# A change to a kernel

A Trainium2 kernel in Tile. Each change is traced through the code before it is run; then its result is given, and at the end why.

## The inputs

From the reference program:

~~~python
D_MODEL = 2048
BATCH = 1
SEQ = 256
DEPTH = 1
N_MIXERS = 3
EPS = 1e-6
GLA_HEADS = 4
GLA_DK = D_MODEL // 2
GLA_DV = D_MODEL
GLA_HK = GLA_DK // GLA_HEADS
GLA_HV = GLA_DV // GLA_HEADS
GLA_RANK = 16
GLA_TAU = 16.0
GLA_CHUNK = 64
GLA_IN = 2 * GLA_DK + 2 * GLA_DV + GLA_RANK
POOL_WINDOWS = (2, 4, 8, 16)
POOL_GROUPS = 4
POOL_GW = D_MODEL // POOL_GROUPS
DIFF_HEADS = 8
DIFF_HD = D_MODEL // DIFF_HEADS // 2
DIFF_VD = 2 * DIFF_HD
Q_BLOCK = 128
REL_BUCKETS = 32
REL_MAX_DIST = 128
FFN_HIDDEN = ((8 * D_MODEL + 3 * 256 - 1) // (3 * 256)) * 256
N_GLA = (DEPTH + 2) // N_MIXERS
N_POOL = (DEPTH + 1) // N_MIXERS
N_DIFF = DEPTH // N_MIXERS
D_HEAD = 128
NSA_HEADS = 8
NSA_KV_GROUPS = 2
NSA_Q_PER_KV = NSA_HEADS // NSA_KV_GROUPS
SB_HEADS = 8
MIX_WIDTH = (NSA_HEADS + SB_HEADS) * D_HEAD
NSA_KV_WIDTH = NSA_KV_GROUPS * D_HEAD
IN_WIDTHS = (NSA_HEADS * D_HEAD,) + (NSA_KV_WIDTH,) * 6 + (NSA_HEADS * 3,) + (SB_HEADS * D_HEAD,) * 3
IN_COLS = sum(IN_WIDTHS)
def setup_inputs(seed=0):
    out = dict(first_inputs(seed))
    for name, value in second_inputs(seed + 1).items():
        if name != "x":
            out[name + "_2"] = value
    return out
def setup_inputs(seed=0):
    import zlib
    import numpy as np
    out = dict(_drawn_inputs(seed))
    spreads = {}
    factors = {'gla_b_a': 3.096,
     'gla_g_norm': 5.999,
     't5_table_2': 3.016,
     'norm_mix_2': 5.576,
     'cmp_pos_k_2': 8.0,
     'cmp_pos_v_2': 8.0,
     'norm_mem_q_2': 8.0,
     'norm_mem_kv_2': 8.0,
     'norm_ffn_2': 58.432,
     'norm_final_2': 7.708}
    for name, (base, spread) in spreads.items():
        noise = np.random.default_rng([zlib.crc32(name.encode()), seed]).standard_normal(out[name].shape)
        drawn = base * np.exp(spread * noise) if base else spread * noise
        out[name] = __import__('jax').numpy.asarray(drawn.astype(out[name].dtype))
    for name, factor in factors.items():
        out[name] = (out[name] * factor).astype(out[name].dtype)
    return out
~~~

## The kernel

This version passes the check below. Parts that the changes do not touch are left out, as marked.

~~~python
import math
from contextlib import ExitStack
import numpy as np
import concourse.bass as bass
import concourse.tile as tile
from concourse import mybir
F32 = mybir.dt.float32
F32R = mybir.dt.float32r
U32 = mybir.dt.uint32
U8 = mybir.dt.uint8
AF = mybir.ActivationFunctionType
ALU = mybir.AluOpType
PSUM = bass.MemoryType.PSUM
DRAM = bass.MemoryType.DRAM
P = 128
T = 256
D = 2048
KT = D // P
EPS = 1e-6
FF = 5632
FCH = 4
FJ = FF // P // FCH
NEG = -1e30
LEVELS = (64, 32, 16, 8, 4, 2, 1)
N_SPILL = 56
LAG = 4
PER = 3
def weight_order(a):
    r = []
    def add(srcs, w=2048, pool=0):
        for n, s in enumerate(srcs):
            r.append((s, w, bool(pool) and n % pool == pool - 1))
    def rows(t, lo, hi):
        return [t[n] for n in range(lo, hi)]
    add([a["w_alr"]], KT * 16)
    add(rows(a["w_qk"], 0, 16))
    for h in range(4):
        add([a["w_v"][h, g] for g in range(4)])
    add(rows(a["w_r"], 0, 16))
    add(rows(a["w_go"], 0, 16))
    for c in range(FCH):
        add(rows(a["w_gu"], 2 * FJ * c, 2 * FJ * (c + 1)))
        add([a["w_dn"][c, n] for n in range(16)], FJ * P)
    add(rows(a["w_in2"], 0, 16))
    for c in range(2):
        add([a["w_in2v"][c, g] for g in range(4)])
    add(rows(a["w_in2"], 24, 32))
    add([a["w_in2v"][2, g] for g in range(4)])
    add([a["w_gate"]], KT * 24)
    add(rows(a["w_in2"], 16, 24))
    add(rows(a["w_mk"], 0, 4))
    add(rows(a["w_out2"], 0, 16))
    add(rows(a["w_mq"], 0, 4))
    add([a["w_mv"][g] for g in range(4)])
    add(rows(a["w_mo"], 0, 4))
    add(rows(a["w_pq"], 0, 16), pool=2)
    add(rows(a["peer_u"], 0, N_SPILL), pool=4)
    n = N_SPILL // 4
    for c in range(32 - n):
        add(rows(a["peer_u"], 4 * (n + c), 4 * (n + c) + 4))
        if c < n:
            add([a["peer_v"][c, d] for d in range(4)])
        add([a["peer_v"][n + c, d] for d in range(4)])
    for c in range(32 - n, n):
        add([a["peer_v"][c, d] for d in range(4)])
    return r
def build(tc, a, out, dbg=None):
# ... lines 68 to 70 left out
    with es:
        cp = es.enter_context(tc.tile_pool(name="consts", bufs=1))
        wp = es.enter_context(tc.tile_pool(name="weights", bufs=1))
        pl = es.enter_context(tc.tile_pool(name="ps_lin", bufs=4, space=PSUM))
        pa = es.enter_context(tc.tile_pool(name="ps_att", bufs=4, space=PSUM))
        dp = es.enter_context(tc.tile_pool(name="scratch", bufs=1, space=DRAM))
        last_pe = [None]
        def pin(ins):
            if last_pe[0] is not None:
                tc.add_manual_dep(ins.ins, last_pe[0], mybir.DependencyInfo(
                    mybir.DependencyClass.NoSync, mybir.DependencyReason.DATA), reason="order")
            last_pe[0] = ins.ins.name
        def mm(ps, l, r, start=True, stop=True, **kw):
            pin(nc.tensor.matmul(ps, l, r, start=start, stop=stop, **kw))
        def transpose(ps, src):
            pin(nc.tensor.transpose(ps, src, ident[:src.shape[0], :src.shape[0]]))
        def mm3(ps, lh, ll, rh, rl, start, stop):
            mm(ps, lh, rh, start, False)
            mm(ps, lh, rl, False, False)
            mm(ps, ll, rh, False, stop)
        fillers = []
        def pump(n=1):
            while n > 0 and fillers:
                try:
                    next(fillers[0])
                    n -= 1
                except StopIteration:
                    fillers.pop(0)
        def together(*gens):
            gens = list(gens)
            while gens:
                for g in list(gens):
                    try:
                        next(g)
                    except StopIteration:
                        gens.remove(g)
                yield
        def drain():
            while fillers:
                pump()
        def ctile(name, shape, dt=F32, src=None):
            t = cp.tile(list(shape), dt, name=name, tag=name)
            if src is not None:
                nc.sync.dma_start(t, src)
            return t
        x = ctile("x", [P, KT, T])
        gains = ctile("gains", [P, 7, KT], src=a["gains"])
        xh = ctile("xh", [P, KT, T], F32R)
        xl = ctile("xl", [P, KT, T], F32R)
# ... lines 120 to 122 left out
        ones = ctile("ones", [P, P])
# ... lines 124 to 128 left out
        rstd = ctile("rstd", [P, T])
        rcol = ctile("rcol", [P, 2])
        acc = ctile("acc", [P, 2, T])
        def split(h, l, src, eng=None):
            nc.scalar.activation(h, src, AF.Copy)
            (eng or nc.vector).tensor_tensor(l, src, h.bitcast(F32), ALU.subtract)
        order = weight_order(a)
        st = dict(next=0, ext=None, nr=2, nw=2, held=[])
        raw_free, w_free, ready = [0, 1], [0, 1], []
        def buffers(pool, nr=2, nw=2):
            st.update(ext=pool, nr=nr, nw=nw)
            for free, n in ((raw_free, nr), (w_free, nw)):
                free[:] = [i for i in free if i < n]
            for free, n, busy in ((raw_free, nr, []), (w_free, nw, [r[3] for r in ready] + st["held"])):
                free += [i for i in range(n) if i not in free and i not in busy]
        def wtile(tag, i, dt=F32):
            pool = wp if i < 2 else st["ext"]
            return pool.tile([P, 2048], dt, name=tag, tag=f"{tag}{i}", bufs=1)
        def raw_tile():
            i = raw_free.pop(0)
            raw_free.append(i)
            return wtile("wr", i)
        def load_ahead(most=99):
            while w_free and st["next"] < len(order) and most > 0:
                most -= 1
                src, w, pool = order[st["next"]]
                st["next"] += 1
                raw = raw_tile()
                nc.sync.dma_start(raw[:, :w], src)
                i = w_free.pop(0)
                h, l = wtile("wh", i, F32R), wtile("wl", i, F32R)
                split(h[:, :w], l[:, :w], raw[:, :w], nc.gpsimd if pool else None)
                ready.append((w, h, l, i))
        def weight(kt, n, hold=False):
            if not hold:
                w_free.extend(i for i in st["held"] if i < st["nw"])
                st["held"] = []
            load_ahead()
            w, h, l, i = ready.pop(0)
            st["held"].append(i)
            assert w == kt * n, (w, kt, n)
            v = lambda t: t[:, :w].rearrange("p (k n) -> p k n", n=n)
            return v(h), v(l)
        def lin(pairs, ah, al, evac, kt=KT, late=(), hook=None, rate=0):
            for j in range(pairs):
                ps = pl.tile([P, 2, T], F32, name="lin", tag="lin")
                if j == 0 and late:
                    ws = [weight(kt, P), weight(kt, P, hold=True)]
                    early = [k for k in range(kt) if k not in late]
                    for ks_ in (early, late):
                        for i, (wh, wl) in enumerate(ws):
                            for k in ks_:
                                first, end = i == 0 and k == early[0], k == late[-1]
                                mm(ps[:, i], wh[:, k], ah[:, k], first, False, skip_group_check=True)
                                mm(ps[:, i], wh[:, k], al[:, k], False, False, skip_group_check=True)
                                mm(ps[:, i], wl[:, k], ah[:, k], False, end, skip_group_check=True)
                else:
                    for i in range(2):
                        wh, wl = weight(kt, P)
                        for k in range(kt):
                            mm3(ps[:, i], wh[:, k], wl[:, k], ah[:, k], al[:, k], k == 0, k == kt - 1)
                        if i == 0:
                            pump(rate)
                if hook and j == 0:
                    hook()
                evac(j, ps)
                pump(rate)
        def lin_tok(ah, al, evac, rate=0):
            ps = [pl.tile([P, 512], F32, name="lin", tag="lin") for _ in range(2)]
# ... lines 198 to 209 left out
        def att():
            return pa.tile([P, 512], F32, name="att", tag="att")
        def feed(gi, j, src=None, h=None, l=None):
            src = x[:, 2 * j:2 * j + 2] if src is None else src
            h, l = (xh, xl) if h is None else (h, l)
            for i in range(2):
                k = 2 * j + i
                g = gains[:, gi, k:k + 1]
                nc.scalar.activation(h[:, k], src[:, i], AF.Copy, scale=g)
                nc.vector.scalar_tensor_tensor(l[:, k], src[:, i], g, h[:, k].bitcast(F32), ALU.mult, ALU.subtract)
            square(j, src)
        def square(j, src):
            if j == 0:
                nc.scalar.activation(acc, src, AF.Square)
            else:
                sq = cp.tile([P, 2, T], F32, name="sq", tag="sq", bufs=2)
                nc.scalar.activation(sq, src, AF.Square)
                nc.gpsimd.tensor_tensor(acc, acc, sq, ALU.add)
        def root(dst, ps, scale=1.0):
            t = cp.tile([P, T], F32, name="rt", tag="rt")[:, :ps.shape[1]]
            nc.scalar.activation(t, ps, AF.Sqrt, bias=eps, scale=scale)
            nc.vector.reciprocal(dst, t)
        def rms(cols=None, dst=None):
            ps = att()
            for i in range(2):
                mm(ps[:, :T], ones, acc[:, i], i == 0, i == 1)
            root(rstd if dst is None else dst, ps[:, :T])
            if cols is not None:
                ps = att()
                for tt in range(2):
                    for i in range(2):
                        mm(ps[:, tt:tt + 1], acc[:, i, tt * P:tt * P + P], ones[:, 0:1], i == 0, i == 1)
                root(cols, ps[:, 0:2])
        def rstd_b(n):
            return rstd[:, None, :].to_broadcast([P, n, T])
        def residual(gi=None):
            def evac(j, ps):
                xs = x[:, 2 * j:2 * j + 2]
                nc.vector.tensor_tensor(xs, ps, xs, ALU.add)
                if gi is not None:
                    feed(gi, j)
            return evac
        def show(name, t):
            if name in dbg:
                nc.sync.dma_start(dbg[name], t)
        with ExitStack() as e1:
            g0 = e1.enter_context(tc.tile_pool(name="gla0", bufs=1))
# ... lines 257 to 265 left out
            S0 = g0.tile([P, 4, T], F32, name="S0")
            S1 = g0.tile([P, 4, P], F32, name="S1")
            R = g0.tile([P, KT, T], F32, name="R")
            V, O, RH = {}, {}, {}
            def vtile():
                return g0.tile([P, 2, 512], F32, name="V", tag="V", bufs=5)
            with ExitStack() as e2:
                g1 = e2.enter_context(tc.tile_pool(name="gla1", bufs=1))
                masks = g1.tile([P, 8, P], U8, name="masks")
                E = lambda: g1.tile([P, 8, T], F32, name="E", tag="lv", bufs=2)
# ... lines 276 to 278 left out
                reset = g1.tile([P, T], F32, name="reset")
# ... lines 280 to 283 left out
                qT = g1.tile([P, 8, T], F32, name="qT")
                kT = g1.tile([P, 8, T], F32, name="kT")
                bT = g1.tile([P, 8, T], F32, name="bT")
                alr = g1.tile([16, T], F32, name="alr")
                ps = pl.tile([P, 2, T], F32, name="lin", tag="lin")
# ... lines 289 to 292 left out
                def first():
                    rms(cols=rcol)
                    nc.vector.tensor_tensor(alr, alr_ps[:16, 0], rstd[:16], ALU.mult)
                def decay():
                    z, y = bT, E()
                    for j in range(4):
                        ps = pa.tile([P, 2, T], F32, name="att", tag="att")
# ... lines 300 to 312 left out
                def scores(hf, lt, rt, mask):
                    sl = slice(hf * P, hf * P + P)
                    ps = pa.tile([P, 4, P], F32, name="att", tag="att")
                    for h in range(4):
                        for i in range(2):
                            mm(ps[:, h], lt[:, 2 * h + i, sl], rt[:, 2 * h + i, sl], i == 0, i == 1)
                    dst = S0[:, :, 0:P] if hf == 0 else S1[:, :, :]
                    mb = mask[:, None, :].to_broadcast([P, 4, P])
                    if lt is kT:
                        nc.vector.tensor_tensor(dst, ps, mb, ALU.mult)
                    else:
                        nc.vector.copy_predicated(dst, mb, ps)
                def level(hh):
                    W = E()
# ... lines 327 to 339 left out
                def level_halves():
                    b64 = bT.rearrange("p d (c j) -> p d c j", j=64)
                    W = E()
                    w64 = W.rearrange("p d (c j) -> p d c j", j=64)
                    last = b64[:, :, :, 63]
                    l01 = g1.tile([P, 8, 1], F32, name="l01")
# ... lines 346 to 356 left out
                def score_steps():
                    W = level_halves()
# ... lines 359 to 363 left out
                    ps = pa.tile([P, 4, P], F32, name="att", tag="att")
# ... lines 365 to 369 left out
                    for li in range(len(LEVELS)):
                        W = nxt
# ... lines 372 to 376 left out
                def out_steps():
                    for h in range(4):
                        o = O[h] = vtile().rearrange("p a (b t) -> p (a b) t", t=T)
                        osq = cp.tile([P, 2, T], F32, name="sq", tag="sq", bufs=2)
                        for j in range(2):
                            ps = pa.tile([P, 2, T], F32, name="att", tag="att")
# ... lines 383 to 389 left out
                            else:
                                s = cp.tile([P, 2, T], F32, name="sq", tag="sq", bufs=2)
# ... lines 392 to 397 left out
                        rh = RH[h] = g0.tile([P, T], F32, name="rh", tag="rh", bufs=2)
# ... lines 399 to 401 left out
                def evac_q(j, ps):
                    nc.vector.scalar_tensor_tensor(qT[:, 2 * j:2 * j + 2], ps, 1.0 / 16.0, rstd_b(2), ALU.mult, ALU.mult)
                def evac_k(j, ps):
                    nc.vector.tensor_tensor(kT[:, 2 * j:2 * j + 2], ps, rstd_b(2), ALU.mult)
# ... lines 406 to 413 left out
                    def evac_v(tt, ps, v=V[h]):
                        nc.vector.tensor_scalar(v[:, tt], ps, rcol[:, tt:tt + 1], None, ALU.mult)
                    lin_tok(xh, xl, evac_v, rate=1)
                rt = [0]
                def evac_r(j, ps):
                    t = R[:, 2 * j:2 * j + 2]
                    nc.vector.tensor_tensor(t, ps, rstd_b(2), ALU.mult)
                    nc.scalar.activation(t, t, AF.Silu)
# ... lines 422 to 425 left out
            g2 = e1.enter_context(tc.tile_pool(name="gla2", bufs=1))
            yh = g2.tile([P, KT, T], F32R, name="yh")
            yl = g2.tile([P, KT, T], F32R, name="yl")
            done = [0]
            def ready_pairs():
                while done[0] // 2 in RH and rt[0] > done[0]:
                    j = done[0]
                    y = g2.tile([P, 2, T], F32, name="y", tag="y", bufs=2)
                    for i in range(2):
                        k = 2 * j + i
                        nc.vector.scalar_tensor_tensor(y[:, i], R[:, k], g_norm[:, k % 4:k % 4 + 1],
                                                       O[j // 2][:, k % 4], ALU.mult, ALU.mult)
                    split(yh[:, 2 * j:2 * j + 2], yl[:, 2 * j:2 * j + 2], y)
                    done[0] += 1
# ... lines 440 to 450 left out
        with ExitStack() as e1:
            fp = e1.enter_context(tc.tile_pool(name="ffn", bufs=2))
            buffers(fp, 3, 3)
            for c in range(FCH):
                hh_ = fp.tile([P, FJ, T], F32R, name="hh", tag="hh")
                hl_ = fp.tile([P, FJ, T], F32R, name="hl", tag="hl")
                def evac_gu(j, ps):
                    gu = fp.tile([P, 2, T], F32, name="gu", tag="gu")
                    nc.vector.tensor_tensor(gu, ps, rstd_b(2), ALU.mult)
                    sg = fp.tile([P, T], F32, name="sg", tag="sg")
                    nc.scalar.activation(sg, gu[:, 0], AF.Silu)
                    hv = fp.tile([P, T], F32, name="hv", tag="hv")
                    nc.gpsimd.tensor_tensor(hv, sg, gu[:, 1], ALU.mult)
                    split(hh_[:, j], hl_[:, j], hv)
# ... lines 465 to 471 left out
        SC = P ** -0.5
        mkv = ExitStack()
        mk = mkv.enter_context(tc.tile_pool(name="memkv", bufs=1))
        memK = mk.tile([P, 4, T], F32, name="memK")
        mrstd = mk.tile([P, T], F32, name="mrstd")
        mrcol = mk.tile([P, 2], F32, name="mrcol")
        with ExitStack() as e1:
            m0 = e1.enter_context(tc.tile_pool(name="mix0", bufs=1))
            oh = m0.tile([P, 16, T], F32R, name="oh")
            ol = m0.tile([P, 16, T], F32R, name="ol")
            qn = m0.tile([P, 8, T], F32, name="qn")
            kvn = m0.tile([P, 8, T], F32, name="kvn")
            vn = m0.tile([P, 2, 512], F32, name="vn")
            gt = m0.tile([P, 2, 8, 3], F32, name="gt")
            kc = m0.tile([P, 30], F32, name="kc")
            vc = m0.tile([15, 2, P], F32, name="vc")
            cw2 = m0.tile([P, 2, P], F32, name="cw2")
            nc.sync.dma_start(cw2, a["cmp_w2"])
            pos = m0.tile([P, 2, 32], F32, name="pos")
            nc.sync.dma_start(pos, a["cmp_pos"])
            blk = m0.tile([P, 32, 30], F32, name="blk")
            skew = dp.tile([P, 8 * 384], F32, name="skew")
            with ExitStack() as e2:
                b0 = e2.enter_context(tc.tile_pool(name="sbq", bufs=1))
                e3 = e2.enter_context(ExitStack())
                bp = e3.enter_context(tc.tile_pool(name="bias", bufs=1))
                oneh = bp.tile([33, 384], F32, name="oneh")
                nc.sync.dma_start(oneh, a["onehot"])
                tab = bp.tile([33, 8], F32, name="tab")
                nc.gpsimd.memset(tab, NEG)
                nc.sync.dma_start(tab[0:32], a["t5"])
                def bias_steps():
                    for h in range(8):
                        tb = bp.tile([33, P], F32, name="tb", tag="tb", bufs=2)
                        nc.vector.tensor_copy(tb, tab[:, h:h + 1].to_broadcast([33, P]))
                        ps = att()
                        mm(ps[:, 0:384], tb, oneh)
                        sg = bp.tile([P, 384], F32, name="sg", tag="sg", bufs=2)
                        nc.scalar.activation(sg, ps[:, 0:384], AF.Copy)
                        nc.sync.dma_start(skew[:, h * 384:h * 384 + 384], sg)
                        yield
                sp_ = None
                def scaled(dst, o=0):
                    def evac(j, ps):
                        nc.vector.scalar_tensor_tensor(dst[:, 2 * (j + o):2 * (j + o) + 2], ps, SC, rstd_b(2), ALU.mult, ALU.mult)
                    return evac
                def plain(dst, o=0):
                    def evac(j, ps):
                        nc.vector.tensor_tensor(dst[:, 2 * (j + o):2 * (j + o) + 2], ps, rstd_b(2), ALU.mult)
                    return evac
                def tok(dst, off):
                    def evac(tt, ps):
                        nc.vector.tensor_scalar(dst[:, tt, off:off + 512], ps, rcol[:, tt:tt + 1], None, ALU.mult)
                    return evac
                qs = b0.tile([P, 8, T], F32, name="qs")
                ks = b0.tile([P, 8, T], F32, name="ks")
                vs = b0.tile([P, 2, 1024], F32, name="vs")
                lin(1, xh, xl, scaled(qs), hook=lambda: rms(cols=rcol))
                fillers.append(bias_steps())
                lin(3, xh, xl, scaled(qs, 1), rate=1)
                lin(4, xh, xl, plain(ks), rate=1)
# ... lines 533 to 536 left out
                sp_ = e2.enter_context(tc.tile_pool(name="sb", bufs=2))
                tri = sp_.tile([P, 2, P], F32, name="tri", bufs=1)
                nc.sync.dma_start(tri, a["tri"])
                sbm = sp_.tile([P, 2, 384], F32, name="sbm", bufs=1)
                nc.sync.dma_start(sbm, a["sbm"])
                Z, S, Wt = {}, {}, {}
                def sb_z(h):
                    ps = Z[h] = att()
                    mm(ps[:, 0:T], ks[:, h, 0:P], qs[:, h], True, False, skip_group_check=True)
                    mm(ps[:, T:384], ks[:, h, P:T], qs[:, h, P:T], False, False, skip_group_check=True)
                    l = sp_.tile([P, 384], F32, name="l", tag="l")
                    nc.scalar.activation(l, ps[:, 0:384], AF.Abs)
                    nc.scalar.activation(l, l, AF.Exp, scale=-1.0)
                    nc.scalar.activation(l, l, AF.Ln, bias=one)
                    s = S[h] = sp_.tile([P, 384], F32, name="s", tag="s")
                    nc.vector.scalar_tensor_tensor(s, ps[:, 0:384], 0.0, l, ALU.max, ALU.add)
                    nc.vector.tensor_tensor(s, s, sbm[:, 0], ALU.mult)
                def sb_w(h):
                    ps, s = Z[h], S[h]
                    mm(ps[:, 0:T], tri[:, 0], s[:, 0:T], False, False, skip_group_check=True)
                    mm(ps[:, T:384], tri[:, 0], s[:, T:384], False, True, skip_group_check=True)
                    mm(ps[:, P:T], tri[:, 1], s[:, T:384], False, True, skip_group_check=True)
                    w = Wt[h] = sp_.tile([P, 384], F32, name="w", tag="w")
                    nc.vector.scalar_tensor_tensor(w, ps[:, 0:384], 0.0, sbm[:, 1], ALU.min, ALU.add)
                    nc.scalar.activation(w, w, AF.Exp)
                def sb_o(h):
                    w = Wt[h]
                    po = att()
                    mm(po[:, 0:T], vs[:, 0, h * P:h * P + P], w[:, 0:T], True, False)
                    mm(po[:, P:T], vs[:, 1, h * P:h * P + P], w[:, T:384], False, True)
                    split(oh[:, 8 + h], ol[:, 8 + h], po[:, 0:T])
                def sb_steps():
                    for r in range(10):
                        if r < 8:
                            sb_z(r)
                        if 1 <= r < 9:
                            sb_w(r - 1)
                        if r >= 2:
                            sb_o(r - 2)
                        yield
                CW = {}
                def cmp_steps():
                    for kv in range(2):
# ... lines 580 to 584 left out
                        yield
                        ps = att()
                        for q in range(4):
                            if q % 2 == 0:
                                raw = raw_tile()
                                nc.sync.dma_start(raw, a["cmp_w1"][kv, q // 2])
                            for i in range(8):
                                n = q * 8 + i
                                c = (n % 16) * P
                                mm(ps[:30, 0:P], blk[:, n], raw[:, c:c + P], n == 0, n == 31)
                            yield
                        hid = m0.tile([30, P], F32, name="hid")
                        nc.scalar.activation(hid, ps[:30, 0:P], AF.Gelu_apprx_tanh)
# ... lines 598 to 600 left out
                        hT = m0.tile([P, 30], F32, name="hT")
# ... lines 602 to 622 left out
                gl_ = m0.tile([24, T], F32, name="gl")
# ... lines 624 to 627 left out
                for tt in range(2):
                    transpose(pt[:, tt * 24:tt * 24 + 24], gl_[:, tt * P:tt * P + P])
                nc.scalar.activation(gt.rearrange("p a h b -> p (a h b)"), pt[:, 0:48], AF.Sigmoid)
                lin(1, xh, xl, scaled(qn, 1), rate=1)
                drain()
            with ExitStack() as e2:
                np_ = e2.enter_context(tc.tile_pool(name="nsa", bufs=1))
                biasm = np_.tile([P, 8, 384], F32, name="biasm")
# ... lines 636 to 638 left out
                bcm = np_.tile([P, 2, 8, 15], F32, name="bcm")
# ... lines 640 to 642 left out
                pc = np_.tile([P, 2, 8, 15], F32, name="pc")
                cm = np_.tile([P, 2, 8, 15], F32, name="cm")
                nc.vector.tensor_single_scalar(cm, bcm, 0.5 * NEG, ALU.is_gt)
                def cmp_probs(g):
# ... lines 647 to 652 left out
                    red = np_.tile([P, 2, 4], F32, name="red", tag="red", bufs=2)
# ... lines 654 to 666 left out
                def head_l(h, br):
# ... lines 668 to 671 left out
                    L = Ls[h, br] = np_.tile([P, 384], F32, name="L", tag="L", bufs=4)
                    nc.vector.tensor_tensor(L, ps[:, 0:384], biasm[:, h], ALU.add)
                    mx = np_.tile([P, 4], F32, name="mx", tag="mx", bufs=4)
# ... lines 675 to 682 left out
                def head_t(h, br):
                    pt = att()
                    for b in range(3):
                        transpose(pt[:, b * P:b * P + P], Ls[h, br][:, b * P:b * P + P])
                    pT = Ps[h, br] = np_.tile([P, 384], F32, name="pT", tag="pT", bufs=4)
                    nc.scalar.activation(pT, pt[:, 0:384], AF.Copy)
                    if br == 0:
                        pt = att()
                        for tt in range(2):
                            transpose(pt[:15, tt * P:tt * P + P], pc[:, tt, h])
                        cT = Ps[h, 2] = np_.tile([15, T], F32, name="cT", tag="cT", bufs=2)
                        nc.scalar.activation(cT, pt[:15, 0:T], AF.Copy)
                def head_o(h):
                    g = h // 4
                    po = att()
                    mm(po[:, 0:T], vc[:, g], Ps[h, 2], True, False)
                    for br in range(2):
                        v0 = br * T + g * P
                        pT = Ps[h, br]
                        mm(po[:, 0:T], vn[:, 0, v0:v0 + P], pT[:, 0:T], False, False)
                        mm(po[:, P:T], vn[:, 1, v0:v0 + P], pT[:, T:384], False, br == 1)
                    split(oh[:, h], ol[:, h], po[:, 0:T])
                def nsa_steps():
                    cmp_probs(0)
                    yield
                    n = 16
                    for r in range(n + 5):
                        if r == 5:
                            cmp_probs(1)
                            yield
                        if r < n:
                            head_l(r // 2, r % 2)
                        if 2 <= r < n + 2:
                            head_t((r - 2) // 2, r % 2)
                        if r >= 5 and r % 2 == 1 and (r - 5) // 2 < 8:
                            head_o((r - 5) // 2)
                        yield
                fillers.append(nsa_steps())
                lin(1, xh, xl, scaled(qn, 2), rate=1)
                lin(1, xh, xl, scaled(qn, 3), rate=1)
                for c in range(4):
                    mt = np_.tile([P, 4, T], F32, name="mt", tag="mt", bufs=2)
                    nc.sync.dma_start(mt, a["memT"][:, 4 * c:4 * c + 4])
                    for i in range(2):
                        feed(4, 2 * c + i, mt[:, 2 * i:2 * i + 2])
                def evac_mk(j, ps):
                    nc.vector.tensor_tensor(memK[:, 2 * j:2 * j + 2], ps, mrstd[:, None, :].to_broadcast([P, 2, T]), ALU.mult)
# ... lines 730 to 734 left out
        with ExitStack() as e1:
            mp = e1.enter_context(tc.tile_pool(name="memat", bufs=2))
            qm = mp.tile([P, 4, T], F32, name="qm", bufs=1)
            oh = mp.tile([P, 4, T], F32R, name="moh", bufs=1)
            ol = mp.tile([P, 4, T], F32R, name="mol", bufs=1)
            memV = mp.tile([P, 2, 512], F32, name="memV", bufs=1)
            mh = mp.tile([P, KT, T], F32R, name="mh", bufs=1)
            ml = mp.tile([P, KT, T], F32R, name="ml", bufs=1)
            def evac_mq(j, ps):
                nc.vector.scalar_tensor_tensor(qm[:, 2 * j:2 * j + 2], ps, SC, rstd_b(2), ALU.mult, ALU.mult)
            mL, mP = {}, {}
            def mem_l(h):
                ps = pa.tile([P, 2, T], F32, name="att", tag="att")
                for tt in range(2):
                    mm(ps[:, tt], qm[:, h, tt * P:tt * P + P], memK[:, h])
                mx = mp.tile([P, 4], F32, name="mmx", tag="mmx")
                nc.vector.tensor_reduce(mx[:, 0:2], ps, axis=mybir.AxisListType.X, op=ALU.max, negate=True)
                L = mL[h] = mp.tile([P, 2, T], F32, name="mL", tag="mL", bufs=3)
                for tt in range(2):
                    nc.scalar.activation(L[:, tt], ps[:, tt], AF.Exp, bias=mx[:, tt:tt + 1], accum_out=mx[:, 2 + tt:3 + tt])
                nc.vector.reciprocal(mx[:, 2:4], mx[:, 2:4])
                for tt in range(2):
                    nc.vector.tensor_scalar(L[:, tt], L[:, tt], mx[:, 2 + tt:3 + tt], None, ALU.mult)
            def mem_t(h):
                pt = pa.tile([P, 2, T], F32, name="att", tag="att")
                for mt_ in range(2):
                    for tt in range(2):
                        transpose(pt[:, mt_, tt * P:tt * P + P], mL[h][:, tt, mt_ * P:mt_ * P + P])
                pT = mP[h] = mp.tile([P, 2, T], F32, name="mpT", tag="mpT", bufs=4)
                nc.scalar.activation(pT, pt, AF.Copy)
            def mem_steps():
                for r in range(6):
                    if r < 4:
                        mem_l(r)
                    if r >= 2:
                        mem_t(r - 2)
                    yield
            lin(2, xh, xl, evac_mq, hook=rms)
            for j in range(8):
                mt = mp.tile([P, 2, T], F32, name="mt2", tag="mt2")
# ... lines 775 to 781 left out
            def evac_mv(tt, ps):
                nc.vector.tensor_scalar(memV[:, tt], ps, mrcol[:, tt:tt + 1], None, ALU.mult)
# ... lines 784 to 791 left out
            for n4 in range(4):
                wh, wl = weight(16, P)
                ps = [pl.tile([P, 2, T], F32, name="lin", tag="lin") for _ in range(2)]
# ... lines 795 to 804 left out
        gD = dp.tile([8, P, P * 32], F32, name="gD")
        aD = dp.tile([N_SPILL // 4, P, 4 * T], F32, name="aD")
        with ExitStack() as e1:
            hp = e1.enter_context(tc.tile_pool(name="peer", bufs=2))
            buffers(hp, 3, 3)
            def u_pair(dst):
                def evac(j, ps):
                    am = hp.tile([P, 2, T], F32, name="am", tag="am")
                    nc.vector.tensor_tensor(am, ps, rstd_b(2), ALU.mult)
                    nc.scalar.activation(dst, am, AF.Gelu_apprx_tanh)
                lin(1, xh, xl, evac)
            with ExitStack() as e2:
                gp = e2.enter_context(tc.tile_pool(name="slots", bufs=1))
                iota = gp.tile([P, P], F32, name="iota")
                nc.sync.dma_start(iota, a["iota"])
                gh = gp.tile([P, T], F32R, name="gh")
                gl = gp.tile([P, T], F32R, name="gl")
                iaT = gp.tile([P, T], F32, name="iaT")
                ibT = gp.tile([P, T], F32, name="ibT")
                spilled = [0]
                def u_spill():
                    c, j = spilled[0] // 2, spilled[0] % 2
                    spilled[0] += 1
                    g_ = gp.tile([P, 2, T], F32, name="ga", tag="ga", bufs=2)
                    u_pair(g_)
                    nc.sync.dma_start(aD[c].rearrange("p (a t) -> p a t", t=T)[:, 2 * j:2 * j + 2], g_)
                e3 = e2.enter_context(ExitStack())
                rp = e3.enter_context(tc.tile_pool(name="route", bufs=2))
                sk = rp.tile([P, 16, P], F32, name="sk", bufs=1)
                nc.sync.dma_start(sk, a["sub_keys"])
                bs = rp.tile([P, 2, 8, 16], F32, name="bs", bufs=1)
                ia = rp.tile([P, 2, 8, 16], F32, name="ia", bufs=1)
                ib = rp.tile([P, 2, 8, 16], F32, name="ib", bufs=1)
                def top16(vals, src, idx):
                    s2 = rp.tile([P, T], F32, name="s2", tag="s2")[:, :src.shape[1]]
                    nc.vector.max(vals[:, 0:8], src)
                    nc.vector.match_replace(s2, vals[:, 0:8], src, -3.0e38)
                    nc.vector.max(vals[:, 8:16], s2)
                    nc.vector.max_index(idx[:, 0:8], vals[:, 0:8], src)
                    nc.vector.max_index(idx[:, 8:16], vals[:, 8:16], s2)
                def route(h, q):
                    sc = pa.tile([P, 2, 2, P], F32, name="att", tag="att")
# ... lines 847 to 849 left out
                    tv = rp.tile([P, 2, 2, 16], F32, name="tv", tag="tv")
                    ti = rp.tile([P, 2, 2, 16], U32, name="ti", tag="ti")
                    tf = rp.tile([P, 2, 2, 16], F32, name="tf", tag="tf")
                    ss = rp.tile([P, 2, 2, P], F32, name="ss", tag="ss")
# ... lines 854 to 859 left out
                    cd = rp.tile([P, 2, 112], F32, name="cd", tag="cd")
# ... lines 861 to 866 left out
                    ci = rp.tile([P, 2, 16], U32, name="ci", tag="ci")
                    for tt in range(2):
                        top16(bs[:, tt, h], cd[:, tt], ci[:, tt])
                    cs = rp.tile([P, 2, 32], U32, name="cs", tag="cs")
# ... lines 871 to 873 left out
                    sf = rp.tile([P, 2, 32], F32, name="sf", tag="sf")
                    nc.gpsimd.tensor_copy(sf, cs)
                    cf = rp.tile([P, 2, 32], F32, name="cf", tag="cf")
# ... lines 877 to 881 left out
                    for p, dst in ((0, ia), (1, ib)):
                        e = rp.tile([P, 32, 16], F32, name="e", tag="e")
# ... lines 884 to 891 left out
                def evac_pq(j, ps):
                    q = rp.tile([P, 2, T], F32, name="q", tag="q", bufs=3)
                    nc.scalar.activation(q, ps, AF.Copy)
                    qq.append(q)
# ... lines 896 to 903 left out
                gv = rp.tile([P, 16, 16], F32, name="gv", bufs=1)
                gs = rp.tile([P, 16], F32, name="gs", bufs=1)
# ... lines 906 to 911 left out
                gT = rp.tile([P, T], F32, name="gT", bufs=1)
# ... lines 913 to 920 left out
                rp = e2.enter_context(tc.tile_pool(name="gates", bufs=2))
                AB = {}
                def gates_rows(n):
# ... lines 924 to 926 left out
                    A = rp.tile([P, 4, P], F32R, name="A", tag="A", bufs=PER + 1)
                    B = rp.tile([P, 4, P], F32, name="B", tag="B")
                    Bh = rp.tile([P, 4, P], F32R, name="Bh", tag="Bh", bufs=PER + 1)
                    Bl = rp.tile([P, 4, P], F32R, name="Bl", tag="Bl", bufs=PER + 1)
                    nc.vector.tensor_tensor(A, io, bc(iaT), ALU.is_equal)
                    nc.vector.tensor_tensor(B, io, bc(ibT), ALU.is_equal)
                    nc.gpsimd.tensor_tensor(Bh, B, bc(gh.bitcast(F32)), ALU.mult)
                    nc.gpsimd.tensor_tensor(Bl, B, bc(gl.bitcast(F32)), ALU.mult)
                    AB[n] = A, Bh, Bl
                stage = [None]
                def gates(n):
                    A, Bh, Bl = AB.pop(n)
                    q, b = n // 8, n % 8
                    if b == 0:
                        stage[0] = rp.tile([P, P, 32], F32, name="stage", tag="stage")
                    ps = pa.tile([P, 4, P], F32, name="att", tag="att")
                    for i in range(4):
                        mm(ps[:, i], A[:, i], Bh[:, i], True, False)
                        mm(ps[:, i], A[:, i], Bl[:, i], False, True)
                    nc.scalar.activation(stage[0][:, :, 4 * b:4 * b + 4].rearrange("p b t -> p t b"), ps, AF.Copy)
                    if b == 7:
                        nc.sync.dma_start(gD[q], stage[0].rearrange("p b t -> p (b t)"))
# ... lines 949 to 958 left out
            vp = e1.enter_context(tc.tile_pool(name="peerv", bufs=2))
            H = {}
            def v_prep(c, ga):
                G = vp.tile([P, 8, 4 * 32], F32, name="G", tag="G")
# ... lines 963 to 965 left out
                if ga is None:
                    ga = vp.tile([P, 4, T], F32, name="ga3", tag="ga3")
                    nc.sync.dma_start(ga.rearrange("p a t -> p (a t)"), aD[c])
                hh_ = vp.tile([P, 4, T], F32R, name="ph", tag="ph")
                hl_ = vp.tile([P, 4, T], F32R, name="pl", tag="pl")
# ... lines 971 to 975 left out
            def v_chunk(c, last):
                hh_, hl_ = H.pop(c)
                for dq in range(4):
                    wh, wl = weight(4, 512)
                    for j in range(2):
                        ps = pl.tile([P, 2, T], F32, name="lin", tag="lin")
# ... lines 982 to 991 left out
            for c in range(32 - nch):
                ga = vp.tile([P, 4, T], F32, name="ga2", tag="ga2")
# ... lines 994 to 1002 left out
        with ExitStack() as e1:
            op = e1.enter_context(tc.tile_pool(name="fin", bufs=4))
            rms()
            for j in range(8):
                s = slice(2 * j, 2 * j + 2)
                y = op.tile([P, 2, T], F32, name="y", tag="y", bufs=8)
# ... lines 1009 to 1013 left out
def tiles(w):
    K, N = w.shape
    return w.reshape(K // P, P, N // P, P).transpose(2, 1, 0, 3).reshape(N // P, P, K)
def pieces(w):
    N = w.shape[1]
    return w.reshape(4, 4, P, N // 512, 512).transpose(3, 0, 2, 1, 4).reshape(N // 512, 4, P, 2048)
def cols(w):
    n = w.shape[1]
    return w.reshape(KT, P, n).transpose(1, 0, 2).reshape(P, KT * n)
# ... lines 1023 to 1044 left out
    qn, kc, vc, ks, vs, kw, vw, gt, qb, kb, vb = [w[:, o[j]:o[j + 1]] for j in range(11)]
# ... lines 1046 to 1057 left out
    r["w_pq"] = tiles(i["peer_w_q_2"][0])
# ... lines 1059 to 1079 left out
def kernel(**inputs):
# ... lines 1081 to 1084 left out
    aps = {k: nc.dram_tensor("in_" + k, v.shape, mybir.dt.from_np(v.dtype), kind="ExternalInput").ap()
           for k, v in arrays.items()}
    out = nc.dram_tensor("out_T", (P, KT, T), F32, kind="ExternalOutput").ap()
# ... lines 1088 to 1093 left out
~~~

## The check

Each version is built for the chip and then run in the instruction-level simulator with its race detector on. The run must end, and the outputs must be finite and agree with the reference within bounds. A version can fail by a data race, a semaphore race, a deadlock, NaN or inf, wrong values, a read of memory that it has not written, or a refusal by the build. The simulator fills memory that was never written with NaN and refuses most reads of bytes that still belong to an earlier tile. Tile gives a tile its slot at its first write; tiles of one tag take their slots in the order in which the code first writes them, while other ready work may be reordered; a deadlock over slots is found when the kernel is built.

## Change 1, to the kernel above

~~~diff
--- before.py
+++ after.py
@@ -22,14 +22,13 @@
 FJ = FF // P // FCH
 NEG = -1e30
 LEVELS = (64, 32, 16, 8, 4, 2, 1)
-N_SPILL = 56
+N_SPILL = 64
 LAG = 4
 PER = 3
 def weight_order(a):
     r = []
-    def add(srcs, w=2048, pool=0):
-        for n, s in enumerate(srcs):
-            r.append((s, w, bool(pool) and n % pool == pool - 1))
+    def add(srcs, w=2048, share=False):
+        r.extend((s, w, share) for s in srcs)
     def rows(t, lo, hi):
         return [t[n] for n in range(lo, hi)]
     add([a["w_alr"]], KT * 16)
@@ -53,8 +52,9 @@
     add(rows(a["w_mq"], 0, 4))
     add([a["w_mv"][g] for g in range(4)])
     add(rows(a["w_mo"], 0, 4))
-    add(rows(a["w_pq"], 0, 16), pool=2)
-    add(rows(a["peer_u"], 0, N_SPILL), pool=4)
+    add(rows(a["w_pq"], 0, 16), share=True)
+    add(rows(a["peer_u"], 0, 2 * LAG), share=True)
+    add(rows(a["peer_u"], 2 * LAG, N_SPILL))
     n = N_SPILL // 4
     for c in range(32 - n):
         add(rows(a["peer_u"], 4 * (n + c), 4 * (n + c) + 4))
@@ -88,6 +88,8 @@
             mm(ps, lh, rh, start, False)
             mm(ps, lh, rl, False, False)
             mm(ps, ll, rh, False, stop)
+        def tables(name):
+            tc.keep_in_program_order(nc.scalar.preload_act_table_set(name))
         fillers = []
         def pump(n=1):
             while n > 0 and fillers:
@@ -129,9 +131,12 @@
         rstd = ctile("rstd", [P, T])
         rcol = ctile("rcol", [P, 2])
         acc = ctile("acc", [P, 2, T])
-        def split(h, l, src, eng=None):
+        def split(h, l, src, share=False):
             nc.scalar.activation(h, src, AF.Copy)
-            (eng or nc.vector).tensor_tensor(l, src, h.bitcast(F32), ALU.subtract)
+            w = src.shape[1]
+            parts = [(nc.vector, 0, w)] if not share else [(nc.vector, 0, 5 * w // 8), (nc.gpsimd, 5 * w // 8, w)]
+            for eng, lo, hi in parts:
+                eng.tensor_tensor(l[:, lo:hi], src[:, lo:hi], h.bitcast(F32)[:, lo:hi], ALU.subtract)
         order = weight_order(a)
         st = dict(next=0, ext=None, nr=2, nw=2, held=[])
         raw_free, w_free, ready = [0, 1], [0, 1], []
@@ -151,13 +156,13 @@
         def load_ahead(most=99):
             while w_free and st["next"] < len(order) and most > 0:
                 most -= 1
-                src, w, pool = order[st["next"]]
+                src, w, share = order[st["next"]]
                 st["next"] += 1
                 raw = raw_tile()
                 nc.sync.dma_start(raw[:, :w], src)
                 i = w_free.pop(0)
                 h, l = wtile("wh", i, F32R), wtile("wl", i, F32R)
-                split(h[:, :w], l[:, :w], raw[:, :w], nc.gpsimd if pool else None)
+                split(h[:, :w], l[:, :w], raw[:, :w], share)
                 ready.append((w, h, l, i))
         def weight(kt, n, hold=False):
             if not hold:
@@ -221,24 +226,28 @@
         def square(j, src):
             if j == 0:
                 nc.scalar.activation(acc, src, AF.Square)
+                return
+            sq = cp.tile([P, 2, T], F32, name="sq", tag="sq", bufs=2)
+            nc.scalar.activation(sq, src, AF.Square)
+            if j < 7:
+                nc.gpsimd.tensor_tensor(acc, acc, sq, ALU.add)
             else:
-                sq = cp.tile([P, 2, T], F32, name="sq", tag="sq", bufs=2)
-                nc.scalar.activation(sq, src, AF.Square)
-                nc.gpsimd.tensor_tensor(acc, acc, sq, ALU.add)
+                st["sq"] = sq
         def root(dst, ps, scale=1.0):
             t = cp.tile([P, T], F32, name="rt", tag="rt")[:, :ps.shape[1]]
             nc.scalar.activation(t, ps, AF.Sqrt, bias=eps, scale=scale)
             nc.vector.reciprocal(dst, t)
         def rms(cols=None, dst=None):
             ps = att()
-            for i in range(2):
-                mm(ps[:, :T], ones, acc[:, i], i == 0, i == 1)
+            sums = [t[:, i] for t in (acc, st["sq"]) for i in range(2)]
+            for n, t in enumerate(sums):
+                mm(ps[:, :T], ones, t, n == 0, n == 3)
             root(rstd if dst is None else dst, ps[:, :T])
             if cols is not None:
                 ps = att()
                 for tt in range(2):
-                    for i in range(2):
-                        mm(ps[:, tt:tt + 1], acc[:, i, tt * P:tt * P + P], ones[:, 0:1], i == 0, i == 1)
+                    for n, t in enumerate(sums):
+                        mm(ps[:, tt:tt + 1], t[:, tt * P:tt * P + P], ones[:, 0:1], n == 0, n == 3)
                 root(cols, ps[:, 0:2])
         def rstd_b(n):
             return rstd[:, None, :].to_broadcast([P, n, T])
@@ -526,7 +535,10 @@
                 qs = b0.tile([P, 8, T], F32, name="qs")
                 ks = b0.tile([P, 8, T], F32, name="ks")
                 vs = b0.tile([P, 2, 1024], F32, name="vs")
-                lin(1, xh, xl, scaled(qs), hook=lambda: rms(cols=rcol))
+                def norm_mix():
+                    rms(cols=rcol)
+                    tables("natural_log_exp_and_others")
+                lin(1, xh, xl, scaled(qs), hook=norm_mix)
                 fillers.append(bias_steps())
                 lin(3, xh, xl, scaled(qs, 1), rate=1)
                 lin(4, xh, xl, plain(ks), rate=1)
@@ -544,7 +556,7 @@
                     ps = Z[h] = att()
                     mm(ps[:, 0:T], ks[:, h, 0:P], qs[:, h], True, False, skip_group_check=True)
                     mm(ps[:, T:384], ks[:, h, P:T], qs[:, h, P:T], False, False, skip_group_check=True)
-                    l = sp_.tile([P, 384], F32, name="l", tag="l")
+                    l = sp_.tile([P, 384], F32, name="l", tag="l", bufs=3)
                     nc.scalar.activation(l, ps[:, 0:384], AF.Abs)
                     nc.scalar.activation(l, l, AF.Exp, scale=-1.0)
                     nc.scalar.activation(l, l, AF.Ln, bias=one)
@@ -556,7 +568,7 @@
                     mm(ps[:, 0:T], tri[:, 0], s[:, 0:T], False, False, skip_group_check=True)
                     mm(ps[:, T:384], tri[:, 0], s[:, T:384], False, True, skip_group_check=True)
                     mm(ps[:, P:T], tri[:, 1], s[:, T:384], False, True, skip_group_check=True)
-                    w = Wt[h] = sp_.tile([P, 384], F32, name="w", tag="w")
+                    w = Wt[h] = sp_.tile([P, 384], F32, name="w", tag="l", bufs=3)
                     nc.vector.scalar_tensor_tensor(w, ps[:, 0:384], 0.0, sbm[:, 1], ALU.min, ALU.add)
                     nc.scalar.activation(w, w, AF.Exp)
                 def sb_o(h):
@@ -584,17 +596,23 @@
                                                     pos[:, kv, :, None].to_broadcast([P, 32, 15]), ALU.add)
                         yield
                         ps = att()
-                        for q in range(4):
-                            if q % 2 == 0:
-                                raw = raw_tile()
-                                nc.sync.dma_start(raw, a["cmp_w1"][kv, q // 2])
-                            for i in range(8):
-                                n = q * 8 + i
-                                c = (n % 16) * P
-                                mm(ps[:30, 0:P], blk[:, n], raw[:, c:c + P], n == 0, n == 31)
+                        for q in range(2):
+                            raw = raw_tile()
+                            nc.sync.dma_start(raw, a["cmp_w1"][kv, q])
                             yield
+                            for i in range(16):
+                                n = q * 16 + i
+                                mm(ps[:30, 0:P], blk[:, n], raw[:, i * P:i * P + P], n == 0, n == 31)
                         hid = m0.tile([30, P], F32, name="hid")
-                        nc.scalar.activation(hid, ps[:30, 0:P], AF.Gelu_apprx_tanh)
+                        he = m0.tile([30, P], F32, name="he")
+                        nc.scalar.activation(hid, ps[:30, 0:P], AF.Copy)
+                        nc.vector.tensor_tensor(he, hid, hid, ALU.mult)
+                        nc.vector.tensor_scalar(he, he, 0.044715, 1.0, ALU.mult, ALU.add)
+                        nc.vector.tensor_tensor(he, he, hid, ALU.mult)
+                        nc.scalar.activation(he, he, AF.Exp, scale=-2.0 * math.sqrt(2.0 / math.pi))
+                        nc.vector.tensor_scalar(he, he, 1.0, None, ALU.add)
+                        nc.vector.reciprocal(he, he)
+                        nc.vector.tensor_tensor(hid, hid, he, ALU.mult)
                         yield
                         pt = att()
                         transpose(pt[:, 0:30], hid)
@@ -627,7 +645,10 @@
                 pt = att()
                 for tt in range(2):
                     transpose(pt[:, tt * 24:tt * 24 + 24], gl_[:, tt * P:tt * P + P])
-                nc.scalar.activation(gt.rearrange("p a h b -> p (a h b)"), pt[:, 0:48], AF.Sigmoid)
+                g48 = gt.rearrange("p a h b -> p (a h b)")
+                nc.scalar.activation(g48, pt[:, 0:48], AF.Exp, scale=-1.0)
+                nc.vector.tensor_scalar(g48, g48, 1.0, None, ALU.add)
+                nc.vector.reciprocal(g48, g48)
                 lin(1, xh, xl, scaled(qn, 1), rate=1)
                 drain()
             with ExitStack() as e2:
@@ -720,11 +741,10 @@
                 fillers.append(nsa_steps())
                 lin(1, xh, xl, scaled(qn, 2), rate=1)
                 lin(1, xh, xl, scaled(qn, 3), rate=1)
-                for c in range(4):
-                    mt = np_.tile([P, 4, T], F32, name="mt", tag="mt", bufs=2)
-                    nc.sync.dma_start(mt, a["memT"][:, 4 * c:4 * c + 4])
-                    for i in range(2):
-                        feed(4, 2 * c + i, mt[:, 2 * i:2 * i + 2])
+                for j in range(8):
+                    mt = np_.tile([P, 2, T], F32, name="mt", tag="mt", bufs=3)
+                    nc.sync.dma_start(mt, a["memT"][:, 2 * j:2 * j + 2])
+                    feed(4, j, mt)
                 def evac_mk(j, ps):
                     nc.vector.tensor_tensor(memK[:, 2 * j:2 * j + 2], ps, mrstd[:, None, :].to_broadcast([P, 2, T]), ALU.mult)
                 lin(2, xh, xl, evac_mk, hook=lambda: rms(cols=mrcol, dst=mrstd), rate=2)
@@ -926,24 +946,26 @@
                     io = iota[:, None, :].to_broadcast([P, 4, P])
                     A = rp.tile([P, 4, P], F32R, name="A", tag="A", bufs=PER + 1)
                     B = rp.tile([P, 4, P], F32, name="B", tag="B")
-                    Bh = rp.tile([P, 4, P], F32R, name="Bh", tag="Bh", bufs=PER + 1)
-                    Bl = rp.tile([P, 4, P], F32R, name="Bl", tag="Bl", bufs=PER + 1)
+                    Bg = rp.tile([P, 4, 2, P], F32R, name="Bg", tag="Bg", bufs=PER + 1)
                     nc.vector.tensor_tensor(A, io, bc(iaT), ALU.is_equal)
                     nc.vector.tensor_tensor(B, io, bc(ibT), ALU.is_equal)
-                    nc.gpsimd.tensor_tensor(Bh, B, bc(gh.bitcast(F32)), ALU.mult)
-                    nc.gpsimd.tensor_tensor(Bl, B, bc(gl.bitcast(F32)), ALU.mult)
-                    AB[n] = A, Bh, Bl
+                    nc.gpsimd.tensor_tensor(Bg[:, :, 0], B, bc(gh.bitcast(F32)), ALU.mult)
+                    nc.gpsimd.tensor_tensor(Bg[:, :, 1], B, bc(gl.bitcast(F32)), ALU.mult)
+                    AB[n] = A, Bg
                 stage = [None]
                 def gates(n):
-                    A, Bh, Bl = AB.pop(n)
+                    A, Bg = AB.pop(n)
                     q, b = n // 8, n % 8
                     if b == 0:
                         stage[0] = rp.tile([P, P, 32], F32, name="stage", tag="stage")
-                    ps = pa.tile([P, 4, P], F32, name="att", tag="att")
-                    for i in range(4):
-                        mm(ps[:, i], A[:, i], Bh[:, i], True, False)
-                        mm(ps[:, i], A[:, i], Bl[:, i], False, True)
-                    nc.scalar.activation(stage[0][:, :, 4 * b:4 * b + 4].rearrange("p b t -> p t b"), ps, AF.Copy)
+                    for j in range(2):
+                        ps = pa.tile([P, 2, 2, P], F32, name="att", tag="att")
+                        for i in range(2):
+                            mm(ps[:, i], A[:, 2 * j + i], Bg[:, 2 * j + i])
+                        low = rp.tile([P, 2, P], F32, name="low", tag="low")
+                        nc.scalar.activation(low, ps[:, :, 1], AF.Copy)
+                        t = 4 * b + 2 * j
+                        nc.vector.tensor_tensor(stage[0][:, :, t:t + 2].rearrange("p b t -> p t b"), ps[:, :, 0], low, ALU.add)
                     if b == 7:
                         nc.sync.dma_start(gD[q], stage[0].rearrange("p b t -> p (b t)"))
                 made = used = 0
~~~

### Trace

1. Hunks in order.
   - `N_SPILL` goes from 56 to 64; `weight_order` carries `share` instead of `pool`.
   - A `tables` helper is added.
   - `split` may cut columns between VectorE and GpSimd.
   - `square(7)` keeps its tile in `st["sq"]`, and `rms` sums `acc` and that tile on TensorE.
   - `norm_mix` preloads a table set.
   - `l` and `w` share tag "l" with 3 slots.
   - `cmp_steps` loads, yields, then runs 16 matmuls; Gelu becomes an exp form with a new tile `he`.
   - The gate sigmoid becomes exp, add, reciprocal.
   - `mt` becomes 8 tiles of [P,2,T] in 3 slots.
   - Gates use `Bg` [P,4,2,P], two "att" banks per call, and a new tile `low`.

2. Weight order. `n` is 16. `u` rows 0..7 are shared and 8..63 are not, so 64 spilled rows are listed in order. Then c=0..15 adds `u` 64+4c, `peer_v` c (c<16 always true) and `peer_v` 16+c. The tail `range(16, 16)` is empty; before, `range(18, 14)` was empty too. `aD` becomes [16,P,1024]. `u_spill` takes two rows per call, so 32 calls are needed. The loops that call it are left out. `weight` asserts only widths, so a mismatch cannot be excluded from print, but the constants are the ones already used parametrically.

3. Does `split` cover every column? Shared w=2048: VectorE 0..1280, GpSimd 1280..2048. Disjoint and complete. Unshared 3-D sources, such as `y` [P,2,T], give w=2 and the slice 0..2, which is everything. Operands are in SBUF, so GpSimd may take them. Both engines wait on the ScalarE write of `h` through the tile dependencies.

4. Does `st["sq"]` survive until `rms`? Tag "sq" has 2 slots. j=1..7 take slots 0,1,0,1,0,1,0. j=7 is not added into `acc`; the four matmuls read acc[:,0], acc[:,1], sq[:,0], sq[:,1] with start at n=0 and stop at n=3, so the sum is complete. The next user of slot 0 waits for those reads, which come earlier in program order. For memory, `feed(4, j, mt)` runs 0..7, then `rms(cols=mrcol, dst=mrstd)` reads the fresh tile. `out_steps` also uses tag "sq", but it needs `V`, scaled by `rcol`, hence runs after the first `rms`. In `cols`, column tt=1 starts after column 0 is finished; start clears bits, not data, as the Trainium skill's PSUM page states.

5. Tag "l" with 3 slots. First writes in order: l0 s0; l1 s1, w0 s2; l2 s0, w1 s1, then `sb_o(0)` reads w0; l3 s2, w2 s0, then `sb_o(1)` reads w1; l4 s1, w3 s2. Does l3 wait for a reader behind it? w0's readers are in `sb_o(0)` at r=2, before l3 at r=3. w1 into s1 needs l1 dead: its last reader is the `s` write in `sb_z(1)`, at r=1. At the tail, r=8 writes w7 and r=9 only reads. No cycle.

6. `cmp_steps` raw slot across a yield. Is the weight stream able to wait on the held raw while the pinned TensorE order puts the cmp matmuls later? Suppose two raw slots: cmp takes 0, the next load takes 1, a second takes 0 and waits for the cmp matmuls. In `lin` with rate=1 a pump follows each weight, so one load falls in the gap. Even two calls close: the weight loaded at call 2 is first consumed at call 3, after the pump. The earlier form also held raw over one yield. The pump spacing in `lin_tok` is left out. Indices: q=0 gives n 0..15, q=1 gives 16..31; columns i*P stay inside 2048, start at 0 and stop at 31.

7. Gelu algebra. he = h², then 0.044715h²+1, times h, then exp(-2·sqrt(2/π)·he), plus 1, reciprocal, times h: h·sigmoid(2u), which equals the tanh form. Can exp overflow? The exponent passes 88 when h is below about -9.7. `norm_mix_2` is scaled 5.576 and `cmp_pos` 8.0, so large `hid` is conceivable; the base spreads are not printed. If it overflows, inf+1 is inf, the reciprocal is 0 and h·0 is -0, the right limit; the output stays finite. An inf on the way remains a possible trigger if the simulator rejects intermediates, and this stays open.

8. Sigmoid gate: 1/(1+exp(-x)), in place on `g48`, a contiguous SBUF view. ScalarE reads PSUM, then VectorE works in SBUF. Legal. `tables` only preloads a set; the Trainium skill's ScalarE page says a compiler pass inserts a load before every activation that needs one, so later Sqrt is covered. The two tc/nc names it calls appear nowhere else in print, so their existence is not shown.

9. Gates. `Bg[:, 2j+i]` is [P,2,P], 256 moving columns; `ps[:, i]` is [P,2,P], and the tile is 2·2·128·4 = 2048 bytes, one bank. Each matmul has default start and stop. The second start clears only bits, and the first half is complete. `low` copies the low product; VectorE adds `ps[:, :, 0]` (one PSUM input) and `low` (SBUF) into `stage` viewed [P,2,P]. t runs 4b, 4b+2: b=0 gives 0..3, b=7 gives 28..31. All 32 columns are written before the DMA. ScalarE and VectorE both read the same bank; Tile serialises same-bank accesses. `Bg` halves are both written by GpSimd before the matmuls, 4 slots against PER=3 ahead.

10. Space in the gates scope, per partition. Printed constants: 49152 + 448 + 512 + 1024 + 8 + 2048 + 4096 + 1024 = 58312. Weights 6·8192 = 49152. Peer: 24576 + 4096 = 28672. Slots: 512 + 4096 + 4096 = 8704. Gates: A 8192, B 4096, Bg 16384, stage 32768, low 2·1024 = 63488. Sum 208328 bytes against about 212,800 (about 208 KiB), leaving about 4,500 for the left-out constants, such as `ident` (512), `eps` and `one`. The growth is 2048 and it appears to fit; hidden tiles above about 4.5 KB would break it, and none of that size is shown.

11. `mt`: 3·2048 = 6144 bytes replaces 8192, and slice 2j..2j+2 covers 0..16. `he` adds 512 while tag "w" leaves, saving 1536 net.

12. Weighing. No certain fault follows from the printed lines. The riskiest new accesses are the raw tile held over a yield, closed by the pump after each weight in `lin`, and the exp that may overflow in the Gelu, closed by the reciprocal giving 0. Remaining doubt sits in that intermediate inf, the unseen spill loops and the narrow space. The forecast is a pass.

Verdict before the run: it passes the check (chance of passing: 69 in 100).

### Result

The version produced NaN or inf.

~~~text
NonfiniteError: dt.float32@he_13526_set:[[128, 30], [1, 128]]_acted has 130 nonfinite elements, 3.3854166666666665%
~~~

## Trying a fix

Step 7 left this open: the `AF.Exp` output of `he`, 30 by 128, holds inf where `hid` is very negative. The message's 130 nonfinite of 3840 elements, 3.3854%, are refused before `reciprocal` can give 0. Step 8's gate exp has the same unbounded form.

~~~diff
--- before.py
+++ after.py
@@ -610,4 +610,5 @@
                         nc.vector.tensor_scalar(he, he, 0.044715, 1.0, ALU.mult, ALU.add)
                         nc.vector.tensor_tensor(he, he, hid, ALU.mult)
+                        nc.vector.tensor_scalar(he, he, -50.0, None, ALU.max)
                         nc.scalar.activation(he, he, AF.Exp, scale=-2.0 * math.sqrt(2.0 / math.pi))
                         nc.vector.tensor_scalar(he, he, 1.0, None, ALU.add)
@@ -647,5 +648,6 @@
                     transpose(pt[:, tt * 24:tt * 24 + 24], gl_[:, tt * P:tt * P + P])
                 g48 = gt.rearrange("p a h b -> p (a h b)")
-                nc.scalar.activation(g48, pt[:, 0:48], AF.Exp, scale=-1.0)
+                nc.vector.tensor_scalar(g48, pt[:, 0:48], -80.0, None, ALU.max)
+                nc.scalar.activation(g48, g48, AF.Exp, scale=-1.0)
                 nc.vector.tensor_scalar(g48, g48, 1.0, None, ALU.add)
                 nc.vector.reciprocal(g48, g48)
~~~

Clamping `he` at -50 bounds the exponent at about 79.8, and the gate's at 80, both under 88, so each exp stays finite. The reciprocal is then about 2e-35, a normal number, so the results remain effectively 0. No tile is added, and the gate clamp takes one PSUM input. What remains open is whatever the early stop hid: the spill loops, the gates, the space total and the accuracy of the later stages. Chance of passing: 83 in 100.

The patched version passed the check.

The run confirms that with both exps bounded the check passes, without a run on a chip. The patch cures the overflow and adds only one elementwise VectorE instruction at each place. The change keeps its exp forms and gives up nothing; a clamped argument alters only results that are already negligible. The gate clamp was not tested alone, so the need for it is not proven. No other unbounded exp appears in the printed lines that the change adds.

## Why change 1 failed

The check lists "NaN or inf" among the failures without limiting it to outputs, and the run was stopped at an intermediate: an inf there fails even if later lines would turn it into zero. The fp32 exponential overflows above about 88.7, which the exponent -2·sqrt(2/π)·he reaches once h is below about -10.06. Before the change `AF.Gelu_apprx_tanh` and `AF.Sigmoid` formed no such intermediate in the kernel's tiles. By IEEE rules 1/inf would be 0 and the limit correct, so harm on a chip is unclear.

The trace in hindsight. Step 7 found the place but left it open. Step 12 then counted the same exp as "closed by the reciprocal giving 0", though it still listed the intermediate inf as a doubt. A later reciprocal closes an output, not an intermediate. The check's wording on inf should have counted against a pass. The factors 8.0 on `cmp_pos_k_2` and `cmp_pos_v_2` and 5.576 on `norm_mix_2`, beside an unbounded exp, should have moved the forecast to NaN or inf, though the base spreads that fix the size of `hid` are not printed.

Step 7's threshold was also loose: at h = -9.7 the exponent is about 80.6, and it passes 88.7 near -10.06.

Step 8 checked only legality and never asked the range of `AF.Exp, scale=-1.0` on the gate, which overflows below about -88.7. The patched version bounds it as well.

Step 11's net saving is wrong: tags "l" and "w" go from four slots to three, 1536 bytes, and `he` takes 512, leaving 1024. The sum in step 10 recounts correctly.

To carry over. Where a change rebuilds a Gelu or sigmoid from a bare exp, find the input at which the fp32 exp overflows and look for a clamp before it, or for a bound that keeps the input short of that value. A later reciprocal does not help when the check rejects inf in intermediates.
